# A change to a kernel

A Trainium2 kernel in raw Bass. Each change is traced through the code before it is run; then its result is given, and at the end why.

## The inputs

From the reference program:

~~~python
D_MODEL = 1024
BATCH = 1
SEQ = 256
DEPTH = 1
N_HEADS = 8
HEAD_DIM = D_MODEL // (2 * N_HEADS)
V_DIM = 2 * HEAD_DIM
ATT_QK_WIDTH = N_HEADS * 2 * HEAD_DIM
ATT_V_WIDTH = N_HEADS * V_DIM
ROPE_DIM = HEAD_DIM // 4
ROPE_THETA = 500000.0
Q_BLOCK = 128
POOL_WINDOWS = (2, 4, 8, 16)
N_POOL_GROUPS = 4
POOL_GROUP_IN = 128
POOL_WIDTH = N_POOL_GROUPS * POOL_GROUP_IN
POOL_GROUP_OUT = D_MODEL // N_POOL_GROUPS
N_BRANCHES = 2
D_FF = 4 * D_MODEL
IN_WIDTH = 2 * ATT_QK_WIDTH + ATT_V_WIDTH + POOL_WIDTH + N_BRANCHES * D_MODEL
RMS_EPS = 1e-6
MEM_LEN = 256
HEAD_DIM_2 = 64
NSA_HEADS = D_MODEL // 128
NSA_KV_HEADS = NSA_HEADS // 4
NSA_GROUP = NSA_HEADS // NSA_KV_HEADS
NSA_WIDTH = NSA_HEADS * HEAD_DIM_2
NSA_KV_WIDTH = NSA_KV_HEADS * HEAD_DIM_2
CMP_BLOCK = 32
CMP_STRIDE = 16
CMP_HIDDEN = 2 * HEAD_DIM_2
SLC_BLOCK = 64
N_SELECT = 8
WINDOW = 256
NSA_QBLOCK = SLC_BLOCK
GLA_HEADS = 4
GLA_DK = 64
GLA_DV = 128
GLA_KEY_WIDTH = GLA_HEADS * GLA_DK
GLA_GATE_RANK = 16
def setup_inputs(seed=0):
    out = dict(first_inputs(seed))
    for name, value in second_inputs(seed + 1).items():
        if name != "x":
            out[name + "_2"] = value
    return out
def setup_inputs(seed=0):
    import zlib
    import numpy as np
    out = dict(_drawn_inputs(seed))
    spreads = {}
    factors = {'lam_k1': 3.466,
     'lam_q2': 3.657,
     'subln_g': 5.096,
     'norm_mlp_g': 2.691,
     'ln_mix_g_2': 3.661,
     'nsa_gate_b_2': 5.892,
     'cmp_pos_k_2': 8.0,
     'gla_b_alpha_2': 3.26,
     'gla_norm_g_2': 8.0,
     'ln_x_g_2': 8.0,
     'ln_mem_g_2': 8.0,
     'ln_ffn_g_2': 13.692,
     'conv_b_2': 18.196,
     'ln_final_g_2': 7.948,
     'cmp_pos_v_2': 3.666}
    for name, (base, spread) in spreads.items():
        noise = np.random.default_rng([zlib.crc32(name.encode()), seed]).standard_normal(out[name].shape)
        drawn = base * np.exp(spread * noise) if base else spread * noise
        out[name] = __import__('jax').numpy.asarray(drawn.astype(out[name].dtype))
    for name, factor in factors.items():
        out[name] = (out[name] * factor).astype(out[name].dtype)
    return out
~~~

## The kernel

This version passes the check below. Parts that the changes do not touch are left out, as marked.

~~~python
import itertools
import math
from contextlib import ExitStack
import numpy as np
import concourse.bass as bass
from concourse import mybir
F32 = mybir.dt.float32
I32 = mybir.dt.int32
F32R = mybir.dt.float32r
ALU = mybir.AluOpType
ACT = mybir.ActivationFunctionType
AX = mybir.AxisListType.X
# ... lines 13 to 50 left out
def shape_constants():
    c = np.zeros((128, NCONST + NPOOL), np.float32)
# ... lines 53 to 58 left out
    put("cm", np.concatenate([np.zeros((128, 128)), np.where(causal, 0.0, -1e30)], 1))
# ... lines 60 to 72 left out
    pool = np.zeros((128, 4, 3, 128), np.float64)
    for g, w in enumerate((2, 4, 8, 16)):
        for n, (so, to) in enumerate(((0, 0), (0, 128), (128, 128))):
# ... lines 76 to 89 left out
    def wait_ge(self, sem, value):
        if value > self.seen.get(sem, 0):
            self.eng.wait_ge(sem, value)
            self.seen[sem] = value
class Own:
    def __init__(self, sem):
        self.sem, self.n = sem, 0
# ... lines 97 to 108 left out
        self.banks, self.after, self.full, self.read, self.eng = banks, after, full, read, eng
class Schedule:
    def __init__(self, A, full, read, s_unit):
        self.full, self.read, self.s_unit = full, read, s_unit
        self.steps, self.numbers, self.U = [], {}, {}
        self.last = [[] for _ in range(8)]
# ... lines 115 to 190 left out
        after = [w for b in banks for w in self.last[b]]
# ... lines 192 to 319 left out
    def weave(self, main, fill, ratio, until=None):
        acc = 0.0
        for _ in main:
# ... lines 323 to 328 left out
        for _ in fill:
            pass
    def weaved(self, main, fill, ratio):
        acc = 0.0
        for _ in main:
# ... lines 334 to 412 left out
    def all(self, g):
        for _ in g:
# ... lines 415 to 437 left out
    def first_turns(self):
        for i in range(2):
            self.turn_ht(0, i, 0, "X", self.big)
            if i == 0:
                self.step("quarter_hi", k=0)
        for k in range(1, 4):
            self.step("quarter_hi", k=k)
        for i in range(2):
            self.step("quarter_lo", k=i)
            self.turn_lo(0, i, 0)
        for i in range(2):
            self.step("quarter_lo", k=2 + i)
# ... lines 450 to 461 left out
    def given(self, key, main):
        for _ in main:
# ... lines 464 to 471 left out
    def turns(self, key, name, g, bank, fill, lead=(1, 1)):
        for i in range(2):
            for _ in range(lead[i]):
# ... lines 475 to 478 left out
        for _ in fill:
# ... lines 480 to 525 left out
    def gates(self, g):
        for j in GATE_ORDER[2 * g:2 * g + 2]:
            for n, _ in enumerate(self.wide("gate", j, bank=self.gate)):
# ... lines 529 to 776 left out
    def run(self):
# ... lines 778 to 798 left out
        for _ in range(3):
# ... lines 800 to 802 left out
        for _ in range(3):
# ... lines 804 to 821 left out
        for _ in self.keys_and_queries():
# ... lines 823 to 826 left out
        for half in range(2):
            for i, _ in enumerate(self.wide("bn", half, K=4)):
# ... lines 829 to 869 left out
def two_blocks(nc, A, out):
    ctx = ExitStack()
    with ctx:
        def sb(name, *shape, dt=F32):
            return ctx.enter_context(nc.sbuf_tensor(name, list(shape), dt))
        def sem(name):
            return ctx.enter_context(nc.semaphore(name))
# ... lines 877 to 888 left out
        AR, ARr = both("AR", 128, 18432)
# ... lines 890 to 918 left out
        def ar(off, *shape):
            return part(AR, 18432, off, shape)
        def wk(off, *shape):
            return part(WK, 4096, off, shape)
        def ars(off, off2, *shape):
            return Split(part(ARr, 18432, off, shape), part(ARr, 18432, off2, shape), part(AR, 18432, off2, shape))
        def wks(off, off2, *shape):
            return Split(part(WKr, 4096, off, shape), part(WKr, 4096, off2, shape), part(WK, 4096, off2, shape))
        PS = ctx.enter_context(nc.psum_tensor("PS", [128, 8, 512], F32))
        def bank(use):
            return PS[:, use.banks[0], :]
# ... lines 930 to 932 left out
        GAIN = {0: G[0], 1: G[1], 2: G[2], 3: G[3]}
        G_MEM = G[4]
        CB = VC[:, 0, 48:70]
        BA = VC[:, 0, 70:72]
        POS = (VC[:, 0, 72:88], VC[:, 1, 66:82])
        CW = VC[:, 1, 0:66].rearrange("p (t c) -> p t c", t=3)
        Q = ar(0, 2, 1024)
        Kn = ar(2048, 2, 1024)
        QT = ar(4096, 8, 256)
        KT = ar(6144, 8, 256)
        V = ar(8192, 2, 1024)
        UP = ar(10240, 2, 512)
        DT = ar(11264, 4, 256)
        GT = ar(12288, 2, 2048)
        cs = ar(16384, 2, 4, 8)
        rt = ar(16448, 2, 2, 16, 8)
        pm = ar(2048, 4, 3, 128)
        AN = Q
        MG = Kn
        MT = ars(4096, 6144, 8, 256)
        ZT = ars(0, 8192, 32, 256)
        MEM = ar(16384, 2, 1024)
        MEMT = wks(0, 2048, 8, 256)
        lm = st[:, 16:32]
        nlam = lm[:, 4:5]
        QA = ar(0, 4, 256)
        KSW = ar(1024, 2, 256)
        VSW = ar(1536, 2, 2, 128)
        XC = ar(2048, 2, 256)
        XC2 = ar(5120, 2, 256)
        KCT = ar(4096, 2, 256)
        Z = ar(2560, 2, 16, 30)
        GN = ar(4000, 2, 24)
        AL = ar(3584, 256)
        QB = ar(4096, 2, 256)
        KB = ar(4608, 2, 256)
        EB = ar(5120, 2, 256)
        EN = ar(5632, 2, 256)
        EL = ar(6144, 2, 256)
        GAT = ar(6144, 256)
        VB = ar(6656, 2, 512)
        RB = ar(7680, 2, 512)
        MRG = ar(8704, 2, 2048)
        KX = ar(12800, 4, 256)
        VX = ar(13824, 2, 512)
        ONT = ars(2560, 14848, 4, 256)
        OGT = ars(15872, 16896, 4, 256)
        OG = XN[:].rearrange("p i n -> p (i n)")[:, 0:1024].rearrange("p (i n) -> p i n", i=2)
        QL = [part(ARr, 18432, at, (4, 512)) for at in (10752, 6656)]
        VN = XN[:, 0, 0:512].rearrange("p (b n) -> p b n", b=2)
        KC = ar(3840, 2, 15)
        VC2 = ar(3872, 2, 64)
        HC = ar(17920, 2, 30)
        HG, HY = ar(16896, 2, 128), ar(17152, 2, 128)
        Z2 = [ars(8704 + 480 * c, 2560 + 480 * c, 16, 30) for c in range(2)]
        AT = ar(17408, 4, 128)
        ALN = st[:, 96:128].rearrange("p (i n) -> p i n", i=2)
        SQ = [XN[:, 1, 512 * i:512 * i + 512].rearrange("p (h d) -> p h d", h=4) for i in range(2)]
        STATE = [None, EL[:, 0, :].rearrange("p (a e) -> p a e", a=2),
                 EL[:, 1, :].rearrange("p (a e) -> p a e", a=2),
                 XC[:, 0, :].rearrange("p (a e) -> p a e", a=2)]
        MX = ars(4096, 6144, 8, 256)
        QX = ar(0, 4, 256)
        OX = ars(1024, 2048, 4, 256)
        XRS = st[:, 114:116]
        FG = ar(15360, 1024)
        SQX = ar(16384, 2, 1024)
        UT = wk(3072, 2, 256)
        FT = ars(4096, 4096 + 5632, 22, 256)
        XG = ar(0, 2, 1024)
        cm = const("cm")
        dist = const("dist")
        cdist = const("cdist").rearrange("p (i n) -> p i n", i=2)
        cmask = const("cmask").rearrange("p (i n) -> p i n", i=2)
        SC = 128.0 ** -0.5
        full = [sem(f"full{b}") for b in range(8)]
        read = [sem(f"read{b}") for b in range(8)]
        loaded = [sem(f"loaded{i}") for i in range(NSLOT)]
        s_hi, s_lo, s_unit = sem("unit_hi"), sem("unit_lo"), sem("unit_end")
        own_act, own_dve, own_pool = sem("own_act"), sem("own_dve"), sem("own_pool")
# ... lines 1013 to 1019 stand in the diff
        s_out = sem("stored")
        s_eps, s_ssq, s_inv, s_rs, s_xn, s_hth, s_ht = (
            sem(n) for n in ("eps", "rms_sum", "rms_inv", "rms_root", "rows_scaled", "ht_hi", "ht_lo"))
        s_xsq, s_xinv, s_xrt = sem("x_sum"), sem("x_inv"), sem("x_root")
        s_rsq, s_rinv, s_xf = sem("raw_sum"), sem("raw_inv"), sem("x_final1")
        s_txg, s_tsq, s_tinv, s_trt = sem("gained"), sem("two_sums"), sem("two_inv"), sem("two_root")
        s_rope, s_angle, s_cs, s_lsum, s_lexp, s_nlam = (
            sem(n) for n in ("rope", "angle", "cos_sin", "lam_sum", "lam_exp", "nlam"))
        s_amx, s_aex, s_aw, s_an = sem("attn_max"), sem("attn_exp"), sem("attn_w"), sem("attn_rows")
        s_gp, s_p2 = sem("gate_subln"), sem("pool_gated")
        s_msq, s_mrs, s_mgd, s_mTh = sem("subln_inv"), sem("subln_root"), sem("merged"), sem("merged_hi")
        s_zsq, s_zhi, s_z = sem("z_square"), sem("z_hi"), sem("z_lo")
        s_msum, s_mrec, s_mrt, s_memn, s_mth, s_mt = (
            sem(n) for n in ("mem_sum", "mem_inv", "mem_root", "mem_rows", "mem_hi", "mem_lo"))
        s_zc, s_z2h, s_z2, s_cg1, s_cth, s_cg = (
            sem(n) for n in ("cmp_in", "cmp_in_hi", "cmp_in_lo", "cmp_poly", "cmp_tanh", "cmp_gelu"))
        s_gnt, s_gn = sem("nsa_gate_tanh"), sem("nsa_gate")
        s_gab, s_gsp, s_gcum, s_gex, s_gel, s_at = (
            sem(n) for n in ("gla_abs", "gla_log", "gla_cumsum", "gla_exp", "gla_scaled", "gla_masked"))
        s_gms, s_grs, s_grt, s_lao, s_ogh = (
            sem(n) for n in ("gla_inv", "gla_root", "gla_silu", "gla_out", "gla_out_hi"))
        s_rgain = sem("gla_silu_gained")
        s_nmx, s_nex, s_nw, s_onh = sem("nsa_max"), sem("nsa_exp"), sem("nsa_w"), sem("nsa_out_hi")
        s_mxa, s_mxh = sem("mix_sum"), sem("mix_hi")
        s_xqh = sem("xat_query")
        s_xrs, s_xmx, s_xw, s_oxh = sem("xat_scale"), sem("xat_max"), sem("xat_w"), sem("xat_out_hi")
        s_fg, s_fxg, s_fsq, s_finv, s_frt, s_fsc, s_fsa, s_fth = (
            sem(n) for n in ("load_ffn_gain", "ffn_gained", "ffn_sum", "ffn_inv", "ffn_root", "ffn_rows", "ffn_rows_act",
                             "ffn_turned_hi"))
        s_esq, s_einv, s_ert, s_ebias, s_fin2 = (
            sem(n) for n in ("end_sum", "end_inv", "end_root", "end_bias", "final_act"))
        s_xg = sem("end_gained")
        s_zcross = sem("z_cross")
        s_uc, s_yt, s_yh, s_yg, s_fh, s_f, s_fin = (
            sem(n) for n in ("conv_mid", "gelu_poly", "gelu_tanh", "gelu", "ffn_hi", "ffn_lo", "final"))
        S = Schedule(A, full, read, s_unit)
        U = S.U
        HT_STAGE = {"q": 0, "k": 0, "v": 0, "pool": 0, "gate": 0, "up": 1, "qa": 2, "kvc": 2, "kv": 2, "small": 2,
                    "qkb": 2, "vb": 2, "rb": 2, "merge": 2, "xq": 3}
        load_count, slot_sum = [], [0] * NSLOT
        for u, (_, _, _, pieces) in enumerate(S.plan):
            slot_sum[u % NSLOT] += 16 * len(pieces)
            load_count.append(slot_sum[u % NSLOT])
        RMS = {(s["src"], s["i"]): s.k + 1 for s in S.steps if s.name == "rms"}
        SCALED = {(s["stage"], s["i"]): s.k + 1 for s in S.steps if s.name == "scaled"}
        RESIDUAL = {1: "out", 3: "out2"}
        ROPE = {"q": 1, "k": 3}
        RAW = ("q", "k", "v", "pool", "gate")
        END_PARTS = (((0, 512), (512, 1024)), ((0, 512), (512, 768), (768, 1024)))
        END_COUNT = (0, 2)
        END = st[:, 0:16].rearrange("p (i n) -> p i n", i=2)
        def root(i):
            return st[:, 4 * i + 3:4 * i + 4]
        def half_root(i):
            return st[:, 116 + i:117 + i]
        HT_AT = {(s["stage"], s["i"], s["g"]): s.k + 1 for s in S.steps if s.name == "turn_ht"}
        def ht_count(stage, g):
            return max(HT_AT[stage, i, g] for i in range(2))
        def head_pair(n):
            i, g = divmod(n, 4)
            return ONT[:, g, i * 128:i * 128 + 128]
        def pair(n):
            return n // 2 % 2, 2 * (n // 4) + n % 2
        def subln_sums(g):
            return st[:, 64:96].rearrange("p (i n) -> p i n", i=2)[:, :, 4 * g:4 * g + 4]
        def subln_inverse(g):
            return st[:, 64:96].rearrange("p (i n) -> p i n", i=2)[:, :, 8 + 4 * g:12 + 4 * g]
        def pairs(ap):
            return ap.rearrange("p (v g d) -> p g v d", v=2, g=4)
        def query_low(u):
            return QL[u - S.units["qa"][0]]
        def weights(u):
            K, n = S.plan[u][1:3]
            slot = u % NSLOT
            if S.plan[u][0] == "qa":
                return Split(v3(high[slot][:], K, n), query_low(u), v3(low[slot][0][:], K, n))
            return Split(v3(high[slot][:], K, n), v3(low[slot][1][:], K, n), v3(low[slot][0][:], K, n))
        def copied(s):
            key, j = s["key"], s["j"]
            if s.name == "wide":
# ... lines 1100 to 1106 left out
        def tensor_program(eng):
            pe = Engine(eng)
            def mm(o, l, r, start, stop):
                return nc.tensor.matmul(o, l, r, start=start, stop=stop, skip_group_check=True)
            def mm3(o, l, r, start, stop):
                mm(o, l.hi, r.hi, start, False)
                mm(o, l.hi, r.lo, False, False)
                return mm(o, l.lo, r.hi, False, stop)
            def by_low_weights(o, l, k):
                mm(o[:, 0:256], l.lo, HT.hi[:, k, :], k == 0, False)
            def by_high_weights(o, l, k, stop):
                return mm(o, l.hi, HTP[:, k, :, :].rearrange("p a n -> p (a n)"), False, stop)
# ... lines 1119 to 1124 left out
            def unit_ready(u, k):
                if u == 0 and k % 2 == 0:
                    pe.wait_ge(s_ql, k // 2 + 1)
# ... lines 1128 to 1195 left out
            def quad(s):
# ... lines 1197 to 1201 left out
                for h in s["hs"]:
                    c = s["c"] + 128 * h
                    if key == "up":
                        o = PS[:, use.banks[h], :]
# ... lines 1206 to 1235 left out
            def attn_s(s):
# ... lines 1237 to 1244 left out
                bv = PS[:, 4:6, :].rearrange("p c (h n) -> p c h n", h=2)
                for hh in range(2):
                    for c in range(2):
                        h = 2 * hp + hh
                        m = mm(bv[:, c, hh, 0:kend], QT[64 * c:64 * c + 64, h, i * 128:i * 128 + 128],
# ... lines 1250 to 1264 left out
            def attn_v(s):
# ... lines 1266 to 1274 left out
                for hh in range(2):
                    for kt in range(nk):
                        j = hh * nk + kt
                        h = 2 * hp + hh
                        m = mm(bank(use)[:, 128 * hh:128 * hh + 128], wT[:, 128 * j:128 * j + 128],
                               V[:, kt, 128 * h:128 * h + 128], kt == 0, kt == nk - 1)
                m.then_inc(use.full[0], 1)
            def pool_d(s):
# ... lines 1283 to 1289 left out
                mm(bank(use)[:, 0:128], u[0], pm[:, g, 0, :], True, True)
                mm(bank(use)[:, 128:256], u[0], pm[:, g, 1, :], True, False)
                mm(bank(use)[:, 128:256], u[1], pm[:, g, 2, :], False, True).then_inc(use.full[0], 1)
            def pool_o(s):
# ... lines 1294 to 1299 left out
                for gg in range(2):
                    g = 2 * g2 + gg
                    m = mm(bank(use)[:, 256 * gg:256 * gg + 256], DT[:, g, i * 128:i * 128 + 128], wpool[:, g, :],
# ... lines 1303 to 1426 left out
            def cmp_o(s):
# ... lines 1428 to 1432 left out
                if c == 0:
                    m = mm(bank(use)[:, 0:30], w2[:, 0:2, :].rearrange("p a d -> p (a d)"), HC[:, c, :], True, True)
                else:
                    for h in range(2):
                        m = mm(bank(use)[32 * h:32 * h + 15, 0:64], HC[:, c, 15 * h:15 * h + 15], w2[:, 2, :], True, True)
# ... lines 1438 to 1452 left out
            def gla_a(s):
# ... lines 1454 to 1457 left out
                for c in range(2):
                    m = mm(bank(use)[:, 256 * c:256 * c + 256], walp[:, 128 * c:128 * c + 128], AL[0:16, :], True, True)
# ... lines 1460 to 1468 left out
            def gla_s(s):
# ... lines 1470 to 1474 left out
                for c in range(2):
                    for h in range(2):
                        for n in s["ns"]:
                            use = U["gs", n]
                            lo, at = 64 * (n % 2), 128 * c + 64 * h
                            m = mm(bank(use)[64 * h:64 * h + 64, 128 * c:128 * c + 128],
# ... lines 1481 to 1484 left out
            def gla_t(s):
# ... lines 1486 to 1489 left out
                for q in range(2):
                    for p in range(2):
                        use = U["gt", i, p]
                        rr = slice(64 * p, 64 * p + 64)
                        m = mm(bank(use)[:, 128 * q:128 * q + 128], EN[rr, q, 128 * i:128 * i + 128],
# ... lines 1495 to 1497 left out
            def gla_o(s):
# ... lines 1499 to 1502 left out
                for p in range(2):
                    use = U["go", i, p]
                    open_bank(use)
                    for q in range(2):
                        h = 2 * q + p
                        mm(bank(use)[:, 128 * q:128 * q + 128], AT[:, 2 * p + q, :],
                           VB[:, i, 128 * h:128 * h + 128], q == 0, False)
                for half in range(2):
# ... lines 1511 to 1514 left out
                    for q in range(2):
                        for p in range(2):
                            use = U["go", i, p]
                            m = mm(bank(use)[64 * half:64 * half + 64, 128 * q:128 * q + 128],
# ... lines 1519 to 1530 left out
            def nsa_s(s):
# ... lines 1532 to 1539 left out
                bv = PS[:, 4:6, :].rearrange("p c (h n) -> p c h n", h=2)
                for br in range(2):
                    for v in range(2):
                        q = QA[64 * v:64 * v + 64, g, i * 128:i * 128 + 128]
                        m = mm(bv[:, v, br, 0:kend], q, KSW[64 * v:64 * v + 64, br, 0:kend], True, True)
                m.then_inc(use.full[0], 1)
                pe.wait_ge(*U["co", 0].read)
                for v in range(2):
# ... lines 1548 to 1550 left out
                    mm(bank(use)[:, 0:15], q, KC[64 * v:64 * v + 64, 0, :], True, True).then_inc(use.full[0], 1)
# ... lines 1552 to 1567 left out
            def nsa_v(s):
# ... lines 1569 to 1580 left out
                for br in range(2):
                    for kt in range(nk):
                        j = br * nk + kt
                        for v in range(2):
                            wT = wk(2048 + 512 * v, 512)
                            mm(oo[v], VSW[:, br, kt, 64 * v:64 * v + 64], wT[:, 128 * j:128 * j + 128], j == 0, False)
                for v in range(2):
                    m = mm(oo[v], VC2[:, v, :], wk(3072, 128), False, True)
                m.then_inc(use.full[0], 1)
            def xat_s(s):
                h = s["h"]
                use = U["xs", h]
                open_bank(use)
                if h % 2 == 0:
                    pe.wait_ge(s_xqh, h // 2 + 1)
                else:
                    pe.wait_ge(*U["xq", h // 2, 0].read)
                for j in range(2):
                    pe.wait_ge(*U["kx", j, 0].read)
                bv = halves(bank(use))
                for i in range(2):
                    m = mm(bv[:, i, :], QX[:, h, i * 128:i * 128 + 128], KX[:, h, :], True, True)
                m.then_inc(use.full[0], 1)
            def xat_t(s):
                h = s["h"]
                use = U["xt", h]
                Sm = wk(512 * (h % 2), 2, 256)
                pe.wait_ge(s_xw, h + 1)
                open_bank(use)
                for i in range(2):
                    for mt in range(2):
                        at = 256 * mt + 128 * i
                        m = tr(bank(use)[:, at:at + 128], Sm[:, i, 128 * mt:128 * mt + 128])
                m.then_inc(use.full[0], 1)
            def xat_v(s):
                h = s["h"]
                use = U["xv", h]
                pT = wk(1024 + 512 * (h % 2), 2, 256)
                pe.wait_ge(*U["xt", h].read)
                for i in range(2):
                    pe.wait_ge(*U["vx", 0, i].read)
                open_bank(use)
                for mt in range(2):
                    m = mm(bank(use)[:, 0:256], VX[:, mt, 128 * h:128 * h + 128], pT[:, mt, :], mt == 0, mt == 1)
                m.then_inc(use.full[0], 1)
            def ffn_turn(s):
                i, g = s["i"], s["g"]
                use = U["ht", 4, i, g]
                pe.wait_ge(s_fsa if g else s_fsc, i + 1)
                open_bank(use)
                for k in range(4):
                    at = 512 * g + 128 * k
                    m = tr(bank(use)[:, 128 * k:128 * k + 128], XN[:, i, at:at + 128])
                m.then_inc(use.full[0], 1)
            def upt_high(s):
                i, g, u = s["i"], s["g"], s["u"]
                use = U["upt", i]
                w = weights(u)
                if g == 0:
                    open_bank(use)
                pe.wait_ge(s_fth, 2 * i + g + 1)
                for k in range(4 * g, 4 * g + 4):
                    unit_ready(u, k)
                    x, y = HT[:, k, i * 128:i * 128 + 128], w[:, k, :]
                    mm(bank(use)[:, 0:256], x.hi, y.hi, k == 0, False)
                    mm(bank(use)[:, 0:256], x.hi, y.lo, False, False)
            def upt_low(s):
                i, u = s["i"], s["u"]
                use = U["upt", i]
                w = weights(u)
                for k in range(8):
                    if k % 4 == 0:
                        pe.wait_ge(*U["ht", 4, i, k // 4].read)
                    x, y = HT[:, k, i * 128:i * 128 + 128], w[:, k, :]
                    m = mm(bank(use)[:, 0:256], x.lo, y.hi, False, k == 7)
                m.then_inc(use.full[0], 1)
            def upt_turn(s):
                use = U["up2", 0, 0]
                open_bank(use)
                for i in range(2):
                    pe.wait_ge(*U["upt", i].read)
                    for h in range(2):
                        m = tr(bank(use)[:, 256 * h + 128 * i:256 * h + 128 * i + 128], UT[:, i, 128 * h:128 * h + 128])
                m.then_inc(use.full[0], 1)
            def up2_m(s):
                use, h = U["up2", s["j"], s["p"]], s["h"]
                if h == 0:
                    open_bank(use)
# ... lines 1669 to 1674 stand in the diff
                       "small": small, "cmp_m": cmp_m, "cmp_t": cmp_t, "cmp_o": cmp_o, "gat": gat, "al": al,
                       "gla_a": gla_a, "gla_k": gla_k, "gla_s": gla_s, "gla_t": gla_t, "gla_o": gla_o,
                       "gla_T": gla_T, "nsa_s": nsa_s, "nsa_t": nsa_t, "nsa_v": nsa_v, "xat_s": xat_s,
                       "xat_t": xat_t, "xat_v": xat_v, "ffn_turn": ffn_turn, "upt_high": upt_high, "upt_low": upt_low,
                       "upt_turn": upt_turn, "up2_m": up2_m})
        def scalar_program(eng):
            act = Engine(eng)
            own = Own(own_act)
            def fn(o, i, f, bias=0.0, scale=1.0):
                return nc.scalar.activation(o, i, f, bias=bias, scale=scale)
            def fsum(o, i, f, total, bias=0.0, scale=1.0):
                return nc.scalar.activation(o, i, f, bias=bias, scale=scale, accum_out=total)
            def cp(o, i):
                return nc.scalar.activation(o, i, ACT.Copy, bias=0.0, scale=1.0)
            def evacuate(use, o, i):
                if use.eng == "act":
                    act.wait_ge(*use.full)
                    cp(o, i).then_inc(use.read[0], 1)
            def split_hi(s):
                u = s["u"]
                K, n = S.plan[u][1:3]
                half, slot = K * n // 2, u % NSLOT
                if u == 1 and 0 in s["parts"]:
                    act.wait_ge(s_w1, 16)
                else:
                    act.wait_ge(loaded[slot], load_count[u])
                if u >= NSLOT:
                    act.wait_ge(*S.end[u - NSLOT])
                if S.plan[u][0] == "qa":
                    w = weights(u)
                    for k in range(K):
                        m = cp(w.hi[:, k, :].rearrange("p (g v d) -> p g v d", g=4, v=2), pairs(w.f[:, k, :]))
                        if k % 2 == 1:
                            m.then_inc(s_hi, 1)
                    return
                for q in s["parts"]:
                    h = slice(half * q, half * q + half)
                    cp(high[slot][:, h], low[slot][0][:, h]).then_inc(s_hi, 1)
            def quarter_hi(s):
                k = s["k"]
                if k < 2:
                    act.wait_ge(s_w0[k], 16)
                else:
                    act.wait_ge(loaded[0], 16)
                h = slice(512 * k, 512 * k + 512)
                cp(high[0][:, h], low[0][0][:, h]).then_inc(s_hi if k % 2 else s_qh, 1)
            def warm(s):
                act.wait_ge(s_eps, 1)
                fn(eps[:, 1:2], eps[:, 0:1], ACT.Sqrt)
            def squares(i, j):
                h = slice(512 * j, 512 * j + 512)
                return fsum(XN[:, i, h], X[:, i, h], ACT.Square, st[:, 4 * i + j:4 * i + j + 1])
            def rms(s):
                i, src = s["i"], s["src"]
                for j in range(2):
                    act.wait_ge(*U["down2", i, j].read)
                    m = squares(i, j)
                m.then_inc(s_ssq, 1)
                act.wait_ge(s_inv, s.k + 1)
                fn(st[:, 4 * i + 3:4 * i + 4], st[:, 4 * i + 2:4 * i + 3], ACT.Sqrt, scale=1024.0).then_inc(s_rs, 1)
            def end_sums(s):
                i = s["i"]
                for n, (a, b) in enumerate(END_PARTS[i]):
                    if i == 1 and n > 0:
                        act.wait_ge(*U["end", n - 1].read)
                    else:
                        act.wait_ge(*U["down2", i, n].read)
                    fsum(XN[:, i, a:b], X[:, i, a:b], ACT.Square, END[:, i, n:n + 1]).then_inc(s_esq, 1)
                act.wait_ge(s_esq, END_COUNT[i] + len(END_PARTS[i]))
                act.wait_ge(s_ebias, i + 1)
                last = len(END_PARTS[i]) - 1
                fn(END[:, i, 5:6], END[:, i, last:last + 1], ACT.Sqrt, bias=END[:, i, 4:5],
                   scale=1.0 / 1024).then_inc(s_ert, 1)
            def final2(s):
                i = s["i"]
                act.wait_ge(s_xg, 2 * i + 2)
                act.wait_ge(s_einv, i + 1)
                fn(XN[:, i, 640:1024], XG[:, i, 640:1024], ACT.Copy, scale=END[:, i, 6:7]).then_inc(s_fin2, 1)
                act.wait_ge(s_fin2, i + 1)
                nc.scalar.dma_start(ov[:, i, 640:1024], XN[:, i, 640:1024]).then_inc(s_out, 16)
# ... lines 1755 to 1800 left out
            def tall(s):
# ... lines 1802 to 1804 left out
                if key == "up":
# ... lines 1806 to 1811 left out
                    cp(o.f, PS[:, use.banks[0]:use.banks[0] + 2, 256:512]).then_inc(s_zcross, 1)
# ... lines 1813 to 2122 left out
            run_steps({"split_hi": split_hi, "quarter_hi": quarter_hi, "warm": warm, "first_squares": first_squares, "first_roots": first_roots, "rms": rms, "turn_ht": turn_ht, "wide": wide, "tall": tall, "quad": quad,
# ... lines 2124 to 2131 left out
        def vector_program(eng):
# ... lines 2133 to 2167 left out
            def quarter_lo(s):
# ... lines 2169 to 2172 left out
                else:
                    dve.wait_ge(s_qh, k // 2 + 1)
                tt(low[0][1][:, h], low[0][0][:, h], high[0][:, h], ALU.subtract).then_inc(s_lo if k % 2 else s_ql, 1)
# ... lines 2176 to 2286 left out
            def tall(s):
# ... lines 2288 to 2290 left out
                if key == "up":
                    o = ZT[:, 2 * j:2 * j + 2, :]
                    dve.wait_ge(s_zcross, j + 1)
                    tt(o.f, PS[:, use.banks[0]:use.banks[0] + 2, 0:256], o.f, ALU.add).then_inc(use.read[0], 1)
# ... lines 2295 to 2366 left out
            def attn_s(s):
# ... lines 2368 to 2372 left out
                sv = PS[:, 4:6, :].rearrange("p c (h n) -> p (c h) n", h=2)[:, :, 0:kend]
# ... lines 2374 to 2694 left out
            def nsa_b(s):
# ... lines 2696 to 2702 left out
                bv = PS[:, 4:6, :].rearrange("p c (h n) -> p c h n", h=2)
# ... lines 2704 to 2768 left out
                dve.wait_ge(s_xrs, 1)
                stt(mx, mx, -1.0, XRS, ALU.mult, ALU.mult).then_inc(s_xmx, 1)
            def xat_w(s):
                h = s["h"]
                par = h % 2
                Sm = wk(512 * par, 2, 256)
                sm = st[:, 34 + 4 * par:36 + 4 * par]
                dve.wait_ge(*U["xs", h].read)
                nc.vector.reciprocal(sm, sm).then_inc(*own.up())
                dve.wait_ge(*own.now())
                for i in range(2):
                    m = ts(Sm[:, i, :], Sm[:, i, :], sm[:, i:i + 1], None, ALU.mult)
                m.then_inc(s_xw, 1)
            def xat_v(s):
                h = s["h"]
                use = U["xv", h]
                dve.wait_ge(s_oxh, h + 1)
                tt(OX[:, h, :].lo, bank(use)[:, 0:256], OX[:, h, :].hi, ALU.subtract).then_inc(use.read[0], 1)
            def ffn_inverse(s):
                i = s["i"]
                c = st[:, 4 * i:4 * i + 4]
                dve.wait_ge(s_fsq, 2 * i + 1)
                ts(c[:, 2:3], c[:, 0:1], 1024.0 * EPS, None, ALU.add).then_inc(*own.up())
                dve.wait_ge(s_fsq, 2 * i + 2)
                dve.wait_ge(*own.now())
                ts(c[:, 2:3], c[:, 2:3], c[:, 1:2], 1.0 / 1024, ALU.add, ALU.mult).then_inc(*own.up())
                dve.wait_ge(*own.now())
                nc.vector.reciprocal(c[:, 2:3], c[:, 2:3]).then_inc(s_finv, 1)
            def ffn_scaled(s):
                i = s["i"]
                dve.wait_ge(s_frt, i + 1)
                dve.wait_ge(s_fxg, 2 * i + 1)
                ts(XN[:, i, 0:512], XN[:, i, 0:512], root(i), None, ALU.mult).then_inc(s_fsc, 1)
            def ffn_low(s):
                i, g = s["i"], s["g"]
                use = U["ht", 4, i, g]
                o = HT[:, 4 * g:4 * g + 4, i * 128:i * 128 + 128]
                dve.wait_ge(s_fth, 2 * i + g + 1)
                tt(o.lo, bank(use).rearrange("p (k n) -> p k n", k=4), o.hi, ALU.subtract).then_inc(use.read[0], 1)
            def up2_c(s):
                j = s["j"]
                use = U["up2", j, 0]
                Um = wk(1024 * (j % 3), 2, 256)
                dve.wait_ge(s_uc, j + 1)
                for h in range(2):
                    ch = 2 * j + h
                    u = bank(use)[:, 256 * h:256 * h + 256]
                    stt(Um[:, h, 1:256], u[:, 0:255], CW[:, 1, ch:ch + 1], Um[:, h, 1:256], ALU.mult,
                        ALU.add).then_inc(*own.up())
                    dve.wait_ge(*own.now())
                    m = stt(Um[:, h, 2:256], u[:, 0:254], CW[:, 0, ch:ch + 1], Um[:, h, 2:256], ALU.mult, ALU.add)
                m.then_inc(use.read[0], 1)
            def up2_t(s):
                j = s["j"]
                use = U["up2", j, 1]
                o = FT[:, 2 * j:2 * j + 2, :]
                Y = wk(1024 * (j % 3) + 512, 2, 256)
                dve.wait_ge(s_yg, j + 1)
                dve.wait_ge(*use.full)
                tt(o.f, Y, halves(bank(use)), ALU.mult).then_inc(use.read[0], 1)
                dve.wait_ge(s_fh, j + 1)
                tt(o.lo, o.f, o.hi, ALU.subtract).then_inc(s_f, 1)
            def end_sums(s):
                i = s["i"]
                dve.wait_ge(s_esq, END_COUNT[i] + 1)
                if i == 0:
                    ts(END[:, 0, 4:5], END[:, 0, 0:1], 1.0 / 1024, EPS, ALU.mult, ALU.add).then_inc(s_ebias, 1)
                else:
                    ts(END[:, 1, 4:5], END[:, 1, 0:1], 1.0 / 1024, EPS, ALU.mult, ALU.add).then_inc(*own.up())
                    dve.wait_ge(s_esq, END_COUNT[1] + 2)
                    dve.wait_ge(*own.now())
                    stt(END[:, 1, 4:5], END[:, 1, 1:2], 1.0 / 1024, END[:, 1, 4:5], ALU.mult, ALU.add).then_inc(s_ebias, 1)
                    for n in range(2):
                        dve.wait_ge(*U["end", n].read)
                    gained(1, 1)
                dve.wait_ge(s_ert, i + 1)
                nc.vector.reciprocal(END[:, i, 6:7], END[:, i, 5:6]).then_inc(s_einv, 1)
            def final2(s):
                i = s["i"]
                dve.wait_ge(s_einv, i + 1)
# ... lines 2849 to 2854 stand in the diff
                       "turn_qk": turn_qk, "attn_s": attn_s, "attn_w": attn_w, "attn_v": attn_v, "pool_d": pool_d,
                       "pool_o": pool_o, "merge_s": merge_s, "merge_m": merge_m, "merge_t": merge_t, "tiles": tiles,
                       "raw_inverse": raw_inverse, "rows": rows, "end_rows": end_rows, "mem_norm": mem_norm, "mem_t": mem_t,
                       "final1": final1, "kv": kv, "small": small, "cmp_z": cmp_z, "cmp_h": cmp_h, "cmp_g": cmp_g, "cmp_t": cmp_t,
                       "cmp_o": cmp_o, "gat": gat, "al": al, "gla_a": gla_a, "gla_c": gla_c, "gla_m": gla_m, "gla_u": gla_u,
                       "gla_x": gla_x, "gla_n": gla_n, "gla_r": gla_r, "gla_T": gla_T, "nsa_b": nsa_b, "nsa_w": nsa_w,
                       "nsa_l": nsa_l, "mix_turn": mix_turn, "xat_s": xat_s, "xat_w": xat_w, "xat_v": xat_v, "ffn_gain": ffn_gain, "ffn_inverse": ffn_inverse, "ffn_scaled": ffn_scaled,
                       "ffn_low": ffn_low, "up2_c": up2_c, "up2_t": up2_t, "end_sums": end_sums, "final2": final2})
        def gpsimd_program(eng):
            pool = Engine(eng)
            own = Own(own_pool)
            def tt(o, a, b, op):
                return nc.gpsimd.tensor_tensor(o, a, b, op)
            def ts(o, a, s1, s2):
                return nc.gpsimd.tensor_scalar(o, a, s1, s2, ALU.mult, ALU.add)
            def dma(d, s):
                return nc.gpsimd.dma_start(d, s)
            def rows_of(v):
                return v.rearrange("(k p) -> k p", p=128)
            def across(v, n):
                return v.broadcast_to([128, n])
            def load_pm(s):
                for i in range(2):
                    for g in range(2):
                        pool.wait_ge(*U["kT", i, g].read)
                dma(AR[:, 2048:2048 + NPOOL], A["shape_constants"][:, NCONST:NCONST + NPOOL]).then_inc(s_pm, 16)
            def load_grow(s):
                pool.wait_ge(s_p2, 4)
                dma(grow[:], across(A["final_norm_g"].rearrange("(a n) -> a n", a=1), 1024)).then_inc(s_grow, 16)
            def load_mem(s):
                for i in range(2):
                    for g in range(2):
                        pool.wait_ge(*U["mT", i, g].read)
                pool.wait_ge(*U["up", 3, 0].full)
                dma(MEM, A["mem_2"][0].rearrange("(i p) d -> p i d", p=128)).then_inc(s_mem, 16)
            def load_grow2(s):
                pool.wait_ge(s_xf, 4)
                dma(grow[:], across(A["ln_final_g_2"].rearrange("(a n) -> a n", a=1), 1024)).then_inc(s_grow2, 16)
            def load_ffn_gain(s):
                pool.wait_ge(*U["bn", 1, 1].full)
                for half in range(2):
                    pool.wait_ge(*U["bg", half, 1].full)
                dma(FG, across(A["ln_ffn_g_2"][0:1], 1024)).then_inc(s_fg, 16)
            def kvc_in(s):
                xcs = (XC, XC2)
                pool.wait_ge(*U["kvc", 0, 0].read)
                for c in range(2):
                    for h in range(2):
                        src = KCT[64 * h:64 * h + 64, c, :]
                        dma(xcs[c][0:64, h, :], src).then_inc(s_xc[c], 16)
                        dma(xcs[c][64:128, h, 0:255], src[:, 1:256]).then_inc(s_xc[c], 16)
                pool.wait_ge(*U["cols",].read)
                for c in range(2):
                    pool.wait_ge(s_xc[c], 16 * 4)
                    for h in range(2):
                        for half in range(2):
                            sv = xcs[c][:, h, 16 * half:16 * half + 240].rearrange(
                                "p (n j e) -> p j n e", n=15, j=8)[:, :, :, 0]
                            m = tt(Z[:, c, 8 * half:8 * half + 8, 15 * h:15 * h + 15], sv,
                                   POS[c][:, 8 * half:8 * half + 8].unsqueeze(2).broadcast_to([128, 8, 15]), ALU.add)
                    m.then_inc(s_zc, 1)
            def gain_apart(s):
                pool.wait_ge(s_fg, 16)
                pool.wait_ge(s_fxg, 3)
                pool.wait_ge(*U["xo", 1, 1].read)
                tt(XN[:, 1, 512:1024], X[:, 1, 512:1024], FG[:, 512:1024], ALU.mult).then_inc(s_fxg, 1)
            def up2_g(s):
                j = s["j"]
                Um = wk(1024 * (j % 3), 2, 256)
                Y = wk(1024 * (j % 3) + 512, 2, 256)
                pool.wait_ge(*U["up2", j, 0].read)
                tt(Y, Um, Um, ALU.mult).then_inc(*own.up())
                pool.wait_ge(*own.now())
                ts(Y, Y, 0.044715, 1.0).then_inc(*own.up())
                pool.wait_ge(*own.now())
                tt(Y, Y, Um, ALU.mult).then_inc(s_yt, 1)
                pool.wait_ge(s_yh, j + 1)
                ts(Y, Y, 0.5, 0.5).then_inc(*own.up())
                pool.wait_ge(*own.now())
                tt(Y, Y, Um, ALU.mult).then_inc(s_yg, 1)
            pool.wait_ge(s_ql, 1)
# ... lines 2936 to 3027 left out
~~~

## The check

Each version is built for the chip and then run in the instruction-level simulator with its race detector on. The run must end, and the outputs must be finite and agree with the reference within bounds. A version can fail by a data race, a semaphore race, a deadlock, NaN or inf, wrong values, a read of memory that it has not written, or a refusal by the build. The simulator fills memory that was never written with NaN and refuses most reads of bytes that still belong to an earlier tile.

## Change 1, to the kernel above

~~~diff
--- before.py
+++ after.py
@@ -1013,7 +1013,7 @@
         s_x = [[sem(f"load_x{i}{j}") for j in range(2)] for i in range(2)]
         s_w0 = [sem(f"load_quarter{k}") for k in range(2)]
         s_w1 = sem("load_second")
-        s_qh, s_ql = sem("quarter_hi"), sem("quarter_lo")
+        s_qh, s_ql, s_zeros = sem("quarter_hi"), sem("quarter_lo"), sem("zeros")
         s_id, s_g0, s_cst, s_vr, s_pos, s_lam = (sem("load_" + n) for n in ("id", "g0", "cst", "vr", "pos", "lam"))
         s_bc, s_ws, s_pm, s_grow, s_mem, s_grow2 = (sem("load_" + n) for n in ("bc", "ws", "pm", "grow", "mem", "grow2"))
         s_xc = [sem("load_xc0"), sem("load_xc1")]
@@ -1669,6 +1669,9 @@
                 m = turned(bank(use)[:, 256 * h:256 * h + 256], s["u"], 128 * h, 8, "up2")
                 if h == 1:
                     m.then_inc(use.full[0], 1)
+            pe.wait_ge(s_zeros, 1)
+            for _ in range(8):
+                mm(PS[:, 7, :], ARr[:, 0:128], ARr[:, 128:640], True, True)
             run_steps({"gain0": gain0, "turn_ht": turn_ht, "wide": wide, "tall": tall, "quad": quad, "columns": columns,
                        "turn_qk": turn_qk, "attn_s": attn_s, "attn_t": attn_t, "attn_v": attn_v, "pool_d": pool_d,
                        "pool_o": pool_o, "merge_t": merge_t, "tiles": tiles, "rows": rows, "end_rows": end_rows, "mem_t": mem_t, "mix_turn": mix_turn, "kv": kv,
@@ -2849,6 +2852,7 @@
                 dve.wait_ge(s_xg, 2 * i + 2)
                 ts(XN[:, i, 0:256], XG[:, i, 0:256], END[:, i, 6:7], None, ALU.mult).then_inc(s_fin, 1)
                 ts(XN[:, i, 256:640], XG[:, i, 256:640], END[:, i, 6:7], None, ALU.mult).then_inc(s_fin, 1)
+            nc.vector.memset(AR[:, 0:640], 0.0).then_inc(s_zeros, 1)
             nc.vector.memset(eps[:, 0:1], 1.0).then_inc(s_eps, 1)
             run_steps({"split_lo": split_lo, "quarter_lo": quarter_lo, "gain0": gain0, "first_roots": first_roots, "rms": rms, "scaled": scaled, "two_sums": two_sums, "two_gained": two_gained, "turn_ht": turn_ht, "turn_lo": turn_lo, "wide": wide,
                        "tall": tall, "quad": quad, "columns": columns, "angles": angles, "lam": lam,
~~~

### Trace

1. The diff by hunks.
 - Semaphores: a new one, `s_zeros` ("zeros"), is created beside `s_qh` and `s_ql`.
 - `tensor_program`: before `run_steps`, the PE waits `s_zeros >= 1` and issues eight matmuls. Stationary is `ARr[:, 0:128]`, moving `ARr[:, 128:640]`, output `PS[:, 7, :]`, start and stop both True, with no increment.
 - `vector_program`: `memset(AR[:, 0:640], 0.0)` increments `s_zeros` by 1, ahead of the existing `eps` memset.

2. Shapes. Stationary is 128 partitions by 128 columns, moving is 128 by 512, output is 128 by 512 fp32 = 2048 bytes per partition. The Trainium skill's PSUM page gives a bank as 2 KiB and limits one matmul output to one bank, so it fits exactly. Operands lie in SBUF and the output in PSUM, legal for TensorE. The memset is 640 fp32 in SBUF on VectorE, also legal.

3. Who writes the bytes read? The matmuls read AR columns 0 to 639 through `ARr`; the memset writes 0 to 639 through `AR`. `ar` and `ars` use the same width 18432 for both names, and `Split` takes `f` from `AR` at the `off2` of its `ARr` low part, so the two names cover the same bytes. Every byte read is written, and `pe.wait_ge(s_zeros, 1)` stands before the first read. No NaN enters.

4. Does the wait deadlock? The memset is printed just before the `eps` memset and `run_steps` of the vector program, with no wait in front of it in the printed lines. It needs nothing from the PE. `s_zeros` goes 0 to 1 once and is waited once, by value 1, on one engine. No other increment can meet that wait, and nothing clears it.

5. Does the extra DVE instruction shift a count? `own_dve` is advanced through `own.up()`; the memset uses `s_zeros` instead, so `own` numbering stays. `s_eps` still rises once, for ACT's `warm`. The PE additions increment neither `full` nor any other semaphore, so the schedule's numbers are unchanged.

6. Can a later write to AR 0 to 639 overtake the eight reads? `Q = ar(0, 2, 1024)` holds columns 0 to 2047. Its writers are evacuations of "q" products, of the form `act.wait_ge(*use.full)` then the write; `full` is raised by a PE matmul issued after the eight. The skill's tensor engine page states MATMULs start and complete in program order, so that increment covers the reads. The memset is ordered ahead of Q too: memset, `s_zeros`, PE, `full`. `QA`, `ZT`, `QX`, `XG` at offset 0 belong to later stages. The initial loads in lines 2936 to 3027 are left out; the printed destinations `MEM` (16384) and `pm` (2048) miss 0 to 639.

7. Bank 7. Eight writes go into it with no reader. Does its first real user collide? That user is a PE matmul too, behind them in the queue, and writes land in issue order. Another engine reads the bank only after that use's `full`, hence after the eight. The kernel's initial `self.last` lists are empty, so no earlier reader exists.

8. Do leftover accumulate bits hurt? Each of the eight has start True: it clears the bank's bits, overwrites with zeros, and leaves all 512 columns set. A first user without a start would add onto zero; one with a start overwrites. In the printed groups the first matmul carries start, for example `kt == 0` or `q == 0`. Both ways the values stand.

9. Operand type. The matmul reads F32R data which the memset wrote as F32. Would the build insist that F32R operands be produced through an F32R view? Printed code writes `hi` and `lo` through the R views and `f` through `AR`, but hi must be rounded for `lo = f - hi` to work, so that shows no rule. The Trainium skill does not say that a rounded producer is required. Zero is exact in either format, so values are safe; a build refusal remains the open risk.

10. Weighing. Ordering, bounds, initial data and accumulation close on printed lines. The riskiest new access is the read of `ARr[:, 0:640]`, covered at the front by `pe.wait_ge(s_zeros, 1)` and at the back by the `use.full` waits of Q's writers. The likeliest fault left is a refusal over the F32 producer of F32R operands, which no printed line establishes. The forecast is a pass, with moderate confidence.

Verdict before the run: it passes the check (chance of passing: 60 in 100).

### Result

The version read memory that it had not written, or went out of bounds.

~~~text
RuntimeError: Attempt to read data for sbuf tensor AR_r_54 (id: 23) accessed memory that's potentially conflicting with
  - AR_f (line 874, 
~~~

## Trying a fix

The message refuses a read of SBUF tensor `AR_r_54`, id 23, because its bytes conflict with `AR_f`, created at line 874, inside `sb`; the text is cut there. Change 1 writes columns 0 to 639 with `nc.vector.memset(AR[:, 0:640], 0.0)`, so they belong to the float32 tensor. After `s_zeros` the PE reads columns 0 to 127 and 128 to 639 through `ARr`, a second tensor over the same bytes. The wait orders the accesses but does not move ownership. The line that set it off is the new `mm` call. The repair must give writer and reader one name. Reading through `AR` does so and uses float32 operands as `pool_d` does; a memset of the `ARr` slice as it stands would be a float32r memset, which no printed line uses.

~~~diff
--- before.py
+++ after.py
@@ -1672,5 +1672,5 @@
             pe.wait_ge(s_zeros, 1)
             for _ in range(8):
-                mm(PS[:, 7, :], ARr[:, 0:128], ARr[:, 128:640], True, True)
+                mm(PS[:, 7, :], AR[:, 0:128], AR[:, 128:640], True, True)
             run_steps({"gain0": gain0, "turn_ht": turn_ht, "wide": wide, "tall": tall, "quad": quad, "columns": columns,
                        "turn_qk": turn_qk, "attn_s": attn_s, "attn_t": attn_t, "attn_v": attn_v, "pool_d": pool_d,
~~~

Both matmul operands now name the tensor that the memset wrote, over the same 640 columns, so the ownership conflict is gone. Output stays 512 fp32, one bank, and no semaphore count moves. The new risk is a float32 moving operand of 512 columns, wider than the printed float32 matmuls, though within the moving limit. A first writer of these columns or a user of bank 7 on left-out lines could still show a race. A pass is likely. Chance of passing: 85 in 100.

The patched version passed the check.

The run confirms that reading under the memset's name satisfies the check, and that a float32 moving operand of 512 columns passes; the patched version was not run on a chip. It adds no order and keeps the eight matmuls, the full width and the wait. It gives up only the float32r operands. A memset through `ARr` was not tested. The patch only quiets the check: the same bytes are read in the same order, and they hold the same zeros under either name.

## Why change 1 failed

The stated check decides: it refuses most reads of bytes that still belong to an earlier tile, this matmul's read among them, and here the name that last wrote them owns them. The kernel kept to this before the change: `up2_t` writes and reads `o.f`, then rewrites those bytes as `o.lo` through `ARr` before a matmul reads `lo`. On a chip both names reach the same zeros, and `s_zeros` orders the read after the write.

On a chip. Only the checker objects to this; by the code and the pages no harm to the result on a chip follows (not run).

The trace in hindsight. Step 3 stopped short: "the two names cover the same bytes. Every byte read is written". That is true of the addresses, but the step did not ask whether the name under which the bytes had been written mattered.

The new lines have no rewrite like that of `up2_t` between memset and matmul.

Step 9 noticed that `hi` and `lo` go through the R views and `f` through `AR`, but tested this only as a rounding question and called a build refusal the open risk. No run shows that refusal, and the patched version, with `AR` operands, does not raise the question. Step 10 was false: it held that initial data "close on printed lines" and counted the `s_zeros` wait as covering the read, but the wait gives order, not ownership, and the forecast of a pass was wrong. Step 6 inferred the form of Q's writers from code that does not print them.

To carry over. When a change fills a buffer under one of two aliased tensor names and reads it under the other, check that the bytes read were last written under the reading name; the same address and a semaphore do not satisfy this simulator.
